# Attention pipeline: finer signalling of weighted probabilities to the tensor engine, and a new order of vector-engine work in the third attention step

A Trainium2 kernel in raw Bass, reviewed for correctness before it was run.

## The reference

~~~python
import math
import jax, jax.numpy as jnp
from jax import lax
import numpy as np
D_MODEL = 1024
BATCH = 1
SEQ = 512
DEPTH = 2
MEM_LEN = 256
D_FF = 2816
D_CONV = 512
CONV_WIDTH = 31
D_SGU = 512
SGU_GROUPS = 4
SGU_CHUNK = 128
SGU_GROUP_DIM = D_SGU // SGU_GROUPS
NSA_HEADS = 8
NSA_KV_GROUPS = 2
NSA_HEADS_PER_GROUP = NSA_HEADS // NSA_KV_GROUPS
NSA_HEAD_DIM = 64
CMP_LEN = 32
CMP_STRIDE = 16
SEL_BLOCK = 64
TOP_N = 16
WINDOW = 512
Q_BLOCK = 128
X_HEADS = 4
X_HEAD_DIM = 128
N_BRANCHES = 3
NEG_INF = -1e30
FORCE_SCORE = 1e4
EPS = 1e-6
COLS_CONV = 2 * D_CONV
COLS_SGU = 2 * D_SGU
COLS_Q = NSA_HEADS * NSA_HEAD_DIM
COLS_KV = 3 * 2 * NSA_KV_GROUPS * NSA_HEAD_DIM
COLS_NSA_GATE = NSA_HEADS * 3
COLS_MERGE = N_BRANCHES * D_MODEL
IN_COLS = COLS_CONV + COLS_SGU + COLS_Q + COLS_KV + COLS_NSA_GATE + COLS_MERGE
SPLITS = [COLS_CONV,
          COLS_CONV + COLS_SGU,
          COLS_CONV + COLS_SGU + COLS_Q,
          COLS_CONV + COLS_SGU + COLS_Q + COLS_KV,
          COLS_CONV + COLS_SGU + COLS_Q + COLS_KV + COLS_NSA_GATE]
kernel_name = 'hybrid_conv_sgu_nsa_macaron_block'
def _rms_norm(x, g):
    xf = x.astype(jnp.float32)
    y = xf * lax.rsqrt(jnp.mean(xf * xf, axis=-1, keepdims=True) + EPS)
    return (y * g.astype(jnp.float32)).astype(x.dtype)
def _layer_norm(x, g, b):
    xf = x.astype(jnp.float32)
    mu = jnp.mean(xf, axis=-1, keepdims=True)
    var = jnp.mean(jnp.square(xf - mu), axis=-1, keepdims=True)
    y = (xf - mu) * lax.rsqrt(var + EPS)
    return (y * g.astype(jnp.float32) + b.astype(jnp.float32)).astype(x.dtype)
def _masked_softmax(s, mask):
    return jax.nn.softmax(jnp.where(mask, s, NEG_INF), axis=-1)
def _alibi_slopes(n):
    return jnp.asarray(2.0 ** (-8.0 * np.arange(1, n + 1) / n), dtype=jnp.float32)
def _swiglu(x, wi, wo):
    a, b = jnp.split(x @ wi, 2, axis=-1)
    return (jax.nn.silu(a) * b) @ wo
def _conv_module(z, w, bias, ln_g, ln_b):
    a, g = jnp.split(z, 2, axis=-1)
    h = a * jax.nn.sigmoid(g)
    h = lax.conv_general_dilated(h, w[:, None, :], window_strides=(1,),
                                 padding=[(CONV_WIDTH - 1, 0)],
                                 dimension_numbers=('NWC', 'WIO', 'NWC'),
                                 feature_group_count=D_CONV) + bias
    return jax.nn.silu(_layer_norm(h, ln_g, ln_b))
def _spatial_gating(z, norm_g, ws, b):
    B, T = z.shape[0], z.shape[1]
    u, v = jnp.split(jax.nn.gelu(z), 2, axis=-1)
    v = _rms_norm(v, norm_g).reshape(B, T // SGU_CHUNK, SGU_CHUNK, SGU_GROUPS, SGU_GROUP_DIM)
    mixed = jnp.einsum('gts,bcsgk->bctgk', jnp.tril(ws), v) + b.T[None, None, :, :, None]
    return u * mixed.reshape(B, T, D_SGU)
def _compress(x, idx, pe, w1, w2):
    B, G = x.shape[0], x.shape[2]
    blocks = x[:, idx] + pe[:, None, :]
    blocks = jnp.swapaxes(blocks, 2, 3).reshape(B, idx.shape[0], G, -1)
    return jax.nn.silu(blocks @ w1) @ w2
def _nsa(q, kv, gate_logits, q_g, k_g, cmp_pe, cmp_w1, cmp_w2):
    B, T = q.shape[0], q.shape[1]
    G, HG, dh = NSA_KV_GROUPS, NSA_HEADS_PER_GROUP, NSA_HEAD_DIM
    scale = 1.0 / math.sqrt(dh)
    slopes = _alibi_slopes(NSA_HEADS).reshape(G, HG)
    q = _rms_norm(q.reshape(B, T, G, HG, dh), q_g)
    kv = kv.reshape(B, T, 6, G, dh)
    k_cmp, v_cmp, k_sel, v_sel, k_win, v_win = (kv[:, :, i] for i in range(6))
    k_sel = _rms_norm(k_sel, k_g[1])
    k_win = _rms_norm(k_win, k_g[2])
    n_cmp = (T - CMP_LEN) // CMP_STRIDE + 1
    cmp_start = CMP_STRIDE * jnp.arange(n_cmp)
    cmp_idx = cmp_start[:, None] + jnp.arange(CMP_LEN)[None, :]
    cmp_end = cmp_start + CMP_LEN - 1
    kc = _rms_norm(_compress(k_cmp, cmp_idx, cmp_pe[0], cmp_w1[0], cmp_w2[0]), k_g[0])
    vc = _compress(v_cmp, cmp_idx, cmp_pe[1], cmp_w1[1], cmp_w2[1])
    n_sel = T // SEL_BLOCK
    n_top = min(TOP_N, n_sel)
    sel_start = SEL_BLOCK * jnp.arange(n_sel)
    overlap = ((cmp_start[:, None] < sel_start[None, :] + SEL_BLOCK)
               & (cmp_end[:, None] >= sel_start[None, :])).astype(jnp.float32)
    kb = k_sel.reshape(B, n_sel, SEL_BLOCK, G, dh).transpose(0, 3, 1, 2, 4)
    vb = v_sel.reshape(B, n_sel, SEL_BLOCK, G, dh).transpose(0, 3, 1, 2, 4)
    kp = jnp.pad(k_win, ((0, 0), (WINDOW, 0), (0, 0), (0, 0)))
    vp = jnp.pad(v_win, ((0, 0), (WINDOW, 0), (0, 0), (0, 0)))
    n_qb = T // Q_BLOCK
    qb = q.reshape(B, n_qb, Q_BLOCK, G, HG, dh).transpose(1, 0, 2, 3, 4, 5)
    gb = jax.nn.sigmoid(gate_logits).reshape(B, n_qb, Q_BLOCK, G, HG, 3).transpose(1, 0, 2, 3, 4, 5)
    gather = jax.vmap(jax.vmap(lambda blocks, ix: blocks[ix]))
    def block_fn(args):
        c, qc, gc = args
        t = c * Q_BLOCK + jnp.arange(Q_BLOCK)
        d_c = t[:, None] - cmp_end[None, :]
        m_c = d_c >= 0
        s_c = (jnp.einsum('bqghd,bngd->bghqn', qc, kc).astype(jnp.float32) * scale
               - slopes[:, :, None, None] * d_c.astype(jnp.float32))
        p_c = _masked_softmax(s_c, m_c) * m_c
        o_c = jnp.einsum('bghqn,bngd->bqghd', p_c.astype(vc.dtype), vc)
        imp = jnp.einsum('bghqn,nj->bgqj', p_c, overlap)
        cur = t // SEL_BLOCK
        j = jnp.arange(n_sel)
        forced = (j[None, :] == 0) | (j[None, :] == cur[:, None]) | (j[None, :] == cur[:, None] - 1)
        imp = jnp.where(sel_start[None, :] <= t[:, None], jnp.where(forced, FORCE_SCORE, imp), NEG_INF)
        top_val, top_idx = lax.top_k(imp, n_top)
        ks = gather(kb, top_idx)
        vs = gather(vb, top_idx)
        pos = top_idx[..., None] * SEL_BLOCK + jnp.arange(SEL_BLOCK)
        d_s = t[None, None, :, None, None] - pos
        m_s = (top_val > 0.5 * NEG_INF)[..., None] & (d_s >= 0)
        s_s = (jnp.einsum('bqghd,bgqnkd->bghqnk', qc, ks).astype(jnp.float32) * scale
               - slopes[:, :, None, None, None] * d_s[:, :, None].astype(jnp.float32))
        s_s = s_s.reshape(B, G, HG, Q_BLOCK, n_top * SEL_BLOCK)
        m_s = m_s.reshape(B, G, 1, Q_BLOCK, n_top * SEL_BLOCK)
        p_s = _masked_softmax(s_s, m_s)
        o_s = jnp.einsum('bghqm,bgqmd->bqghd', p_s.astype(vs.dtype),
                         vs.reshape(B, G, Q_BLOCK, n_top * SEL_BLOCK, dh))
        kw = lax.dynamic_slice_in_dim(kp, c * Q_BLOCK, Q_BLOCK + WINDOW, axis=1)
        vw = lax.dynamic_slice_in_dim(vp, c * Q_BLOCK, Q_BLOCK + WINDOW, axis=1)
        s_pos = c * Q_BLOCK - WINDOW + jnp.arange(Q_BLOCK + WINDOW)
        d_w = t[:, None] - s_pos[None, :]
        m_w = (d_w >= 0) & (d_w < WINDOW) & (s_pos[None, :] >= 0)
        s_w = (jnp.einsum('bqghd,bsgd->bghqs', qc, kw).astype(jnp.float32) * scale
               - slopes[:, :, None, None] * d_w.astype(jnp.float32))
        p_w = _masked_softmax(s_w, m_w)
        o_w = jnp.einsum('bghqs,bsgd->bqghd', p_w.astype(vw.dtype), vw)
        return gc[..., 0:1] * o_c + gc[..., 1:2] * o_s + gc[..., 2:3] * o_w
    out = lax.map(block_fn, (jnp.arange(n_qb), qb, gb))
    return out.transpose(1, 0, 2, 3, 4, 5).reshape(B, T, NSA_HEADS * dh)
def _memory_cross_attention(h, mem_n, wq, wkv, q_g, k_g, wo):
    B, T = h.shape[0], h.shape[1]
    M = mem_n.shape[1]
    q = _rms_norm((h @ wq).reshape(B, T, X_HEADS, X_HEAD_DIM), q_g)
    k, v = jnp.split(mem_n @ wkv, 2, axis=-1)
    k = _rms_norm(k.reshape(B, M, X_HEADS, X_HEAD_DIM), k_g)
    v = v.reshape(B, M, X_HEADS, X_HEAD_DIM)
    s = jnp.einsum('bthd,bmhd->bhtm', q, k).astype(jnp.float32) / math.sqrt(X_HEAD_DIM)
    p = jax.nn.softmax(s, axis=-1)
    o = jnp.einsum('bhtm,bmhd->bthd', p.astype(v.dtype), v)
    return o.reshape(B, T, X_HEADS * X_HEAD_DIM) @ wo
def setup_inputs(seed: int = 0) -> dict:
    key = jax.random.key(seed)
    ks = list(jax.random.split(key, 40))
    L = DEPTH
    dh = NSA_HEAD_DIM
    def nrm(shape, scale):
        return jax.random.normal(ks.pop(), shape, jnp.float32) * scale
    def gain(shape):
        return 1.0 + nrm(shape, 0.02)
    return {
        'x': nrm((BATCH, SEQ, D_MODEL), 1.0),
        'mem': nrm((BATCH, MEM_LEN, D_MODEL), 1.0),
        'norm_ffn1': gain((L, D_MODEL)),
        'ffn1_wi': nrm((L, D_MODEL, 2 * D_FF), D_MODEL ** -0.5),
        'ffn1_wo': nrm((L, D_FF, D_MODEL), D_FF ** -0.5),
        'norm_mix': gain((L, D_MODEL)),
        'w_in': nrm((L, D_MODEL, IN_COLS), D_MODEL ** -0.5),
        'conv_w': nrm((L, CONV_WIDTH, D_CONV), CONV_WIDTH ** -0.5),
        'conv_b': nrm((L, D_CONV), 0.02),
        'conv_ln_g': gain((L, D_CONV)),
        'conv_ln_b': nrm((L, D_CONV), 0.02),
        'conv_out': nrm((L, D_CONV, D_MODEL), D_CONV ** -0.5),
        'sgu_norm': gain((L, D_SGU)),
        'sgu_ws': nrm((L, SGU_GROUPS, SGU_CHUNK, SGU_CHUNK), SGU_CHUNK ** -0.5),
        'sgu_b': nrm((L, SGU_GROUPS, SGU_CHUNK), 0.02),
        'sgu_out': nrm((L, D_SGU, D_MODEL), D_SGU ** -0.5),
        'nsa_q_norm': gain((L, dh)),
        'nsa_k_norm': gain((L, 3, dh)),
        'cmp_pe': nrm((L, 2, CMP_LEN, dh), 0.1),
        'cmp_w1': nrm((L, 2, CMP_LEN * dh, dh), (CMP_LEN * dh) ** -0.5),
        'cmp_w2': nrm((L, 2, dh, dh), dh ** -0.5),
        'nsa_out': nrm((L, NSA_HEADS * dh, D_MODEL), (NSA_HEADS * dh) ** -0.5),
        'w_out': nrm((L, D_MODEL, D_MODEL), D_MODEL ** -0.5),
        'norm_xattn': gain((L, D_MODEL)),
        'mem_norm': gain((L, D_MODEL)),
        'xq': nrm((L, D_MODEL, X_HEADS * X_HEAD_DIM), D_MODEL ** -0.5),
        'xkv': nrm((L, D_MODEL, 2 * X_HEADS * X_HEAD_DIM), D_MODEL ** -0.5),
        'xq_norm': gain((L, X_HEAD_DIM)),
        'xk_norm': gain((L, X_HEAD_DIM)),
        'xo': nrm((L, X_HEADS * X_HEAD_DIM, D_MODEL), (X_HEADS * X_HEAD_DIM) ** -0.5),
        'norm_ffn2': gain((L, D_MODEL)),
        'ffn2_wi': nrm((L, D_MODEL, 2 * D_FF), D_MODEL ** -0.5),
        'ffn2_wo': nrm((L, D_FF, D_MODEL), D_FF ** -0.5),
    }
def reference(x, mem, norm_ffn1, ffn1_wi, ffn1_wo, norm_mix, w_in,
              conv_w, conv_b, conv_ln_g, conv_ln_b, conv_out,
              sgu_norm, sgu_ws, sgu_b, sgu_out,
              nsa_q_norm, nsa_k_norm, cmp_pe, cmp_w1, cmp_w2, nsa_out,
              w_out, norm_xattn, mem_norm, xq, xkv, xq_norm, xk_norm, xo,
              norm_ffn2, ffn2_wi, ffn2_wo):
    h = x
    for l in range(DEPTH):
        h = h + 0.5 * _swiglu(_rms_norm(h, norm_ffn1[l]), ffn1_wi[l], ffn1_wo[l])
        n = _rms_norm(h, norm_mix[l])
        z = n @ w_in[l]
        z_conv, z_sgu, z_q, z_kv, z_ngate, z_merge = jnp.split(z, SPLITS, axis=-1)
        y_a = _conv_module(z_conv, conv_w[l], conv_b[l], conv_ln_g[l], conv_ln_b[l]) @ conv_out[l]
        y_b = _spatial_gating(z_sgu, sgu_norm[l], sgu_ws[l], sgu_b[l]) @ sgu_out[l]
        y_c = _nsa(z_q, z_kv, z_ngate, nsa_q_norm[l], nsa_k_norm[l],
                   cmp_pe[l], cmp_w1[l], cmp_w2[l]) @ nsa_out[l]
        g_a, g_b, g_c = jnp.split(jax.nn.sigmoid(z_merge), N_BRANCHES, axis=-1)
        h = h + (g_a * y_a + g_b * y_b + g_c * y_c) @ w_out[l]
        h = h + _memory_cross_attention(_rms_norm(h, norm_xattn[l]), _rms_norm(mem, mem_norm[l]),
                                        xq[l], xkv[l], xq_norm[l], xk_norm[l], xo[l])
        h = h + 0.5 * _swiglu(_rms_norm(h, norm_ffn2[l]), ffn2_wi[l], ffn2_wo[l])
    return h
_drawn_inputs = setup_inputs
def setup_inputs(seed=0):
    import zlib
    import numpy as np
    out = dict(_drawn_inputs(seed))
    spreads = {}
    factors = {'norm_ffn1': 4.579,
     'norm_mix': 3.71,
     'conv_b': 3.375,
     'conv_ln_g': 5.616,
     'conv_ln_b': 6.84,
     'sgu_norm': 8.0,
     'sgu_b': 6.235,
     'nsa_q_norm': 8.0,
     'nsa_k_norm': 8.0,
     'norm_xattn': 8.0,
     'mem_norm': 8.0,
     'xq_norm': 8.0,
     'xk_norm': 8.0,
     'norm_ffn2': 5.43}
    for name, (base, spread) in spreads.items():
        noise = np.random.default_rng([zlib.crc32(name.encode()), seed]).standard_normal(out[name].shape)
        drawn = base * np.exp(spread * noise) if base else spread * noise
        out[name] = __import__('jax').numpy.asarray(drawn.astype(out[name].dtype))
    for name, factor in factors.items():
        out[name] = (out[name] * factor).astype(out[name].dtype)
    return out
~~~

## The kernel before

This version passed the check below.

Parts that the change does not touch are left out, as marked.

~~~python
from contextlib import ExitStack
import concourse.bass as bass
from concourse import mybir
F32 = mybir.dt.float32
F32R = mybir.dt.float32r
I32 = mybir.dt.int32
BF16 = mybir.dt.bfloat16
ALU = mybir.AluOpType
ACT = mybir.ActivationFunctionType
AX_X = mybir.AxisListType.X
P = 128
EPS = 1e-6
NEG = -1e30
def trunk(nc, x, mem, norm_ffn1, ffn1_wi, ffn1_wo, norm_mix, w_in, conv_w, conv_b, conv_ln_g,
          conv_ln_b, conv_out, sgu_norm, sgu_ws, sgu_b, sgu_out, nsa_q_norm, nsa_k_norm, cmp_pe,
          cmp_w1, cmp_w2, nsa_out, w_out, norm_xattn, mem_norm, xq, xkv, xq_norm, xk_norm, xo,
          norm_ffn2, ffn2_wi, ffn2_wo, out):
    _, T, D = x.shape
    L = norm_ffn1.shape[0]
    M = mem.shape[1]
    F = ffn1_wo.shape[1]
    CONV_W, DC = conv_w.shape[1:]
    GROUPS, CHUNK = sgu_b.shape[1:]
    DS = sgu_norm.shape[1]
    DH = nsa_q_norm.shape[1]
    XDH = xq_norm.shape[1]
    CMP_LEN = cmp_pe.shape[2]
    HEADS = nsa_out.shape[1] // DH
    KVG = 2
    CMP_STRIDE = CMP_LEN // 2
    NCMP = (T - CMP_LEN) // CMP_STRIDE + 1
    assert T == 512 and D == 1024 and DC == 512 and DS == 512 and CHUNK == P and GROUPS == 4
    assert DH == 64 and HEADS == 8 and XDH == P and M == 256 and F % P == 0 and NCMP == 31
    KD = D // P
    KB = DC // P
    TT = T // P
    FT = F // P
    C_SGU, C_Q = 2 * DC, 2 * DC + 2 * DS
    C_KV = C_Q + HEADS * DH
    C_NG = C_KV + 6 * KVG * DH
    C_MG = C_NG + 3 * HEADS
    PAIRS = HEADS // KVG
    NG = 3 * HEADS
    slope = [2.0 ** (-8.0 * (h + 1) / HEADS) for h in range(HEADS)]
    CH = [8, 8, FT - 16]
    FFN = 2 * FT + 3 * KD
    U_MIX = FFN
    U_CONV = U_MIX
    U_KV = U_CONV + 8
    U_Q0 = U_KV + 6
    U_SGU = U_Q0 + 1
    U_Q1 = U_SGU + 8
    U_NG = U_Q1 + 1
    U_QP2 = U_NG + 2
    U_G = U_QP2 + 2
    U_XK = U_G + 48
    U_WO = U_XK + 4
    U_XQ = U_WO + 8
    U_XV = U_XQ + 4
    U_XO = U_XV + 4
    U_F2 = U_XO + 4
    U = U_F2 + FFN
    assert U % 4 == 0
    ctx = ExitStack()
    with ctx:
        def sb(name, shape, dt=F32):
            return ctx.enter_context(nc.sbuf_tensor(name, shape, dt))
# ... lines 68 to 79 left out
        VW = DH + 1
        vtok = sb("vtok", [P, 4, 4 * VW])
        prob = sb("prob", [P, 6 * T])
        CR = 32
# ... lines 84 to 120 left out
        wc = sb("wc", [P, TT, KVG])
        g8 = sb("g8", [P, PAIRS + 1])
        islope = sb("islope", [P, PAIRS])
        mst = sb("mst", [P, 2])
        exp_table = sb("exp_table", [P, 1])
        NP_ROWS = 94
        NPAR = NP_ROWS + 4 * CONV_W
# ... lines 128 to 130 left out
        TP = T + CONV_W - 1
        cin = convb[:, 0:4 * TP].rearrange("p (j t) -> p j t", j=4)
        cacc = convb[:, 4 * TP:4 * TP + 4 * T].rearrange("p (j t) -> p j t", j=4)
        HL = CMP_LEN // 2
# ... lines 135 to 160 left out
        P_CB, P_LG, P_LB, P_SG = 40, 44, 48, 52
        P_XQ, P_XK, P_NQ, P_NK, P_PE, P_CW = 56, 57, 58, 59, 62, NP_ROWS
        def col(c, rows=slice(0, P)):
            return par[rows, c:c + 1]
        pg = ctx.enter_context(nc.psum_tensor("pg", [P, 4, T], F32))
        pA = ctx.enter_context(nc.psum_tensor("pA", [P, 4, T], F32))
# ... lines 167 to 172 left out
        NSTAT = 16
        COLS = (3, 0, 2, 1)
        NS = PAIRS * TT
        RING = 2
# ... lines 177 to 182 left out
        def entries(s):
            c = COLS[s % TT]
            return [(2, 0)][s % TT:] + [(b, k) for b in range(2) for k in range(c + 1)]
        def groups(s):
            n, first = len(entries(s)), int(s % TT == 0)
            return [entries(s)[0:1]][s % TT:] + [entries(s)[i:i + 2] for i in range(first, n, 2)]
        EXTRA = {3: "q2", 4: "mean", 6: "var", 10: "q3"}
        EXTRA_AT = {3: 4, 4: 4, 6: 5, 10: 3}
        order, seq = ["q1"], []
        for i in range(1, NS + 1):
            for g in range(len(groups(i - 1))):
                order.append((i - 1, g))
                seq.append((i - 1, g))
            if i in EXTRA:
                order.append(EXTRA[i])
        TURN_AT = {1: (0,), 2: (0, 3), 3: (0, 3, 6), 5: (0, 3, 6, 10, 12)}
        VALUE_AT = {1: {8: (0,)}, 2: {8: (0, 1)}, 3: {8: (0, 1), 11: (2,)},
                    5: {8: (0, 1), 14: (2, 3), 17: (4,)}}
        STEP = {key: n for n, key in enumerate(order)}
        GRP = {key: n for n, key in enumerate(seq)}
        NSTEP, NGRP = len(STEP), len(GRP)
        def last_group(s):
            return s, len(groups(s)) - 1
        slots = []
        for i in range(NS):
            if i == 0:
                slots.append("c0")
            slots += [(i, 0), (i, 1)]
            if i % TT == TT - 1 and i // TT + 1 < PAIRS:
                slots.append(f"c{i // TT + 1}")
        SLOT = {key: n for n, key in enumerate(slots)}
        NSC = len(SLOT)
# ... lines 215 to 224 left out
        XSTEP = {key: n for n, key in enumerate(
# ... lines 226 to 230 left out
        def sig(name, per_layer, lead=0):
            rises[name] = (per_layer, lead)
            return ctx.enter_context(nc.semaphore(name))
        def risen(s, layer, n):
            per_layer, lead = rises[s.name]
            return layer * per_layer + (lead + n)
        landed = [sig(f"landed{i}", 32 * (U // 2)) for i in range(2)]
        split_h = sig("split_h", U)
        split_l = sig("split_l", U, 2)
        unit_mm = sig("unit_mm", U, 4)
        evac = sig("evac", U, 8)
        gx_h = sig("gx_h", 4 * KD)
        gx_l = sig("gx_l", 4 * KD)
        sq_done = sig("sq_done", 4 * KD)
        sq_used = sig("sq_used", 4 * KD, 2)
        stat_in = sig("stat_in", NSTAT - 1)
        stat_mm = sig("stat_mm", 9)
        stat_rt = sig("stat_rt", 9)
        rs_ok = sig("rs_ok", 1)
        rs_mm = sig("rs_mm", 1)
        rs_in = sig("rs_in", 1)
        silu = sig("silu", 2 * FT)
        hid_h = sig("hid_h", 2 * FT)
        hid_l = sig("hid_l", 2 * FT)
        small = sig("small", 16 * 13)
        memld = sig("memld", 16 * 1)
        kv_in = sig("kv_in", 1)
        kvx_in = sig("kvx_in", 16 * 8)
        blk_in = sig("blk_in", 1)
        cmp1 = sig("cmp1", 1)
        cmp_act = sig("cmp_act", 1)
        cmp2 = sig("cmp2", 1)
        ws_tr = sig("ws_tr", 1)
        v_mm = sig("v_mm", TT - 1)
        v_sum = sig("v_sum", 1)
        v_tr = sig("v_tr", 2)
        t_free = sig("t_free", 4)
        ng_in = sig("ng_in", 1)
        ng_sig = sig("ng_sig", 1)
        ng_tr = sig("ng_tr", 1)
        conv_sig = sig("conv_sig", 4)
        cin_in = sig("cin_in", 1)
        conv_in = sig("conv_in", 1)
        gelu = sig("gelu", 4)
        vn = sig("vn", 1)
        sg_mm = sig("sg_mm", TT)
        sg_out = sig("sg_out", TT)
        ln_sc = sig("ln_sc", 4)
        br_h = sig("br_h", 8)
        br_l = sig("br_l", 8)
        mg_sig = sig("mg_sig", 24)
        s_mm = sig("s_mm", NSC)
        s_out = sig("s_out", NSC)
        p_exp = sig("p_exp", 2 * NS)
        c_nb = sig("c_nb", PAIRS)
        c_exp = sig("c_exp", PAIRS)
        wt_in = sig("wt_in", NS)
        p_in = sig("p_in", NS)
        p_in_dve = sig("p_in_dve", NS // 2)
        c_in = sig("c_in", PAIRS)
        st_mm = sig("st_mm", NSTEP)
        st_out = sig("st_out", NSTEP)
        pv = sig("pv", NGRP)
        o_st = sig("o_st", 1)
        mid_rt = sig("mid_rt", 4)
        c_h = sig("c_h", PAIRS)
        c_l = sig("c_l", PAIRS)
        m_h = sig("m_h", 8)
        m_in = sig("m_in", 8)
        m_l = sig("m_l", 8)
        mem_st = sig("mem_st", 1)
        mem_sc = sig("mem_sc", 1)
        mem_tr = sig("mem_tr", 4)
        mem_h = sig("mem_h", 4)
        mem_l = sig("mem_l", 4)
        xv_mm = sig("xv_mm", 1)
        x_sq = sig("x_sq", 4)
        xs_mm = sig("xs_mm", 4)
        xst_mm = sig("xst_mm", len(XSTEP))
        xst_out = sig("xst_out", len(XSTEP))
        x_b = sig("x_b", 4)
        x_exp = sig("x_exp", 4)
        x_p = sig("x_p", 4)
        xpv = sig("xpv", 4)
        xo_h = sig("xo_h", 4)
        xo_l = sig("xo_l", 4)
        xo_mm = sig("xo_mm", 4)
        xo_ev = sig("xo_ev", 4)
        par_in = sig("par_in", 1)
        cw_tr = sig("cw_tr", 1)
        q_ok = sig("q_ok", PAIRS)
        xk_ok = sig("xk_ok", 2)
        consts = ctx.enter_context(nc.semaphore("consts"))
        pro_ld = [ctx.enter_context(nc.semaphore(f"pro_ld{i}")) for i in range(2)]
        pro_gain = ctx.enter_context(nc.semaphore("pro_gain"))
        gain_tr = ctx.enter_context(nc.semaphore("gain_tr"))
        gain_in = ctx.enter_context(nc.semaphore("gain_in"))
        par_tr = ctx.enter_context(nc.semaphore("par_tr"))
        pro_par = ctx.enter_context(nc.semaphore("pro_par"))
        pro_tr = ctx.enter_context(nc.semaphore("pro_tr"))
        pro_cp = ctx.enter_context(nc.semaphore("pro_cp"))
        fin_tr = ctx.enter_context(nc.semaphore("fin_tr"))
        fin0_tr = sig("fin0_tr", 0)
        fin0_cp = sig("fin0_cp", 0)
        fin_act = ctx.enter_context(nc.semaphore("fin_act"))
        fin_dve = ctx.enter_context(nc.semaphore("fin_dve"))
        FIN = (fin_act, fin_act, fin_dve, fin_act)
        def fin_count(n):
            return FIN[:n + 1].count(FIN[n])
        stored = ctx.enter_context(nc.semaphore("stored"))
        pconst = ctx.enter_context(nc.semaphore("pconst"))
        def first_bank(k):
            return pg[:, k - 3, :] if 4 <= k < 7 else pA[:, k % 4 if k < 4 else 0, :]
        block = ctx.enter_context(nc.Block())
        BR = {"B": 4, "A": 0, "C": 4}
        CT = 0
        BRANCH = (1, 0, 2)
# ... lines 348 to 599 left out
        def _(pe):
# ... lines 601 to 620 left out
            def by_token(l, u0, done, xh, xl, tiles=TT, behind=(), between=None):
                for i in range(4):
                    u = u0 + i
                    pe.wait_ge(split_l, risen(split_l, l, u + 1))
                    for a in range(tiles):
# ... lines 626 to 629 left out
                        for h in range(2):
# ... lines 631 to 633 left out
                            for x_, w_ in ((xh, high), (xl, high), (xh, low)):
                                last = mm(o, x_[:, k, at], w_, start=(k == 0 and x_ is xh and w_ is high),
                                          stop=(k == KD - 1 and w_ is low))
                                if h == 1 and w_ is low:
                                    if a == tiles - 1:
                                        last.then_inc(unit_mm, 1)
                                    elif i == 3:
                                        last.then_inc(done, 1)
                                if between:
# ... lines 643 to 724 left out
            for l in range(L):
# ... lines 726 to 777 left out
                         behind=(compressed, key_norm, lambda: stat(l, 5, bdon)))
                for j in range(4, 8):
                    unit(l, U_SGU + j, 0, KD, gH, gL)
                unit(l, U_Q1, 0, KD, gH, gL)
                for i in range(2):
                    unit(l, U_NG + i, 0, 4, lambda k: gxH[:, 4 * i + k, :],
                         lambda k: gxL[:, 4 * i + k, :])
                def gates_turned():
                    pe.wait_ge(t_free, risen(t_free, l, 3))
                    pe.wait_ge(ng_sig, risen(ng_sig, l, 1))
                    for a in range(TT):
                        last = turn(pT[:, a * P:(a + 1) * P], hb[:, a * P:(a + 1) * P])
                    last.then_inc(ng_tr, 1)
                def mixed(c):
                    if c == 0:
                        pe.wait_ge(vn, risen(vn, l, 1))
                        pe.wait_ge(stat_rt, risen(stat_rt, l, 6))
                    if c:
                        pe.wait_ge(sg_out, risen(sg_out, l, c))
                    for g in range(GROUPS):
                        last = mm(pO[:, g * P:(g + 1) * P], vG[:, c, g * P:(g + 1) * P],
                                  wsT[:, g, :], start=True, stop=True)
                    last.then_inc(sg_mm, 1)
                def scores(key):
                    q = SLOT[key]
                    if q:
                        pe.wait_ge(s_out, risen(s_out, l, q))
                    if isinstance(key, str):
                        j = int(key[1:])
                        pe.wait_ge(q_ok, risen(q_ok, l, j + 1))
                        for c in range(TT):
                            for e in range(KVG):
                                h = slice(e * DH, (e + 1) * DH)
                                last = mm(pS[:, e, 32 * c:32 * c + NCMP],
                                          qT[h, j, c * P:(c + 1) * P], kcn[h, 0:NCMP],
                                          start=True, stop=True)
                    else:
                        s, b = key
                        j, c = pair_col(s)
                        n = (c + 1) * P
                        for e in range(KVG):
                            h = slice(e * DH, (e + 1) * DH)
                            last = mm(pS[:, e, 0:n], qT[h, j, c * P:(c + 1) * P], kT[h, b, 0:n],
                                      start=True, stop=True)
                    last.then_inc(s_mm, 1)
                def t_bank(key):
                    n = STEP[key]
                    if n:
                        pe.wait_ge(st_out, risen(st_out, l, n))
                    else:
                        pe.wait_ge(t_free, risen(t_free, l, 4))
                    return pT
                def turned(s, g):
                    j, c = pair_col(s)
                    bank = t_bank((s, g))
                    pe.wait_ge(p_in, risen(p_in, l, s + 1))
                    if s >= NS // 2:
                        pe.wait_ge(p_in_dve, risen(p_in_dve, l, s - NS // 2 + 1))
                    for x, (b, k) in enumerate(groups(s)[g]):
                        if b == 2:
                            pe.wait_ge(c_in, risen(c_in, l, j + 1))
                            for c in range(TT):
                                last = turn(bank[0:2 * CR, c * P:(c + 1) * P],
                                            pc[:, j % 2, c, :, :].rearrange("p e n -> p (e n)"))
                            continue
                        for e in range(KVG):
                            at = slice((2 * x + e) * P, (2 * x + e + 1) * P)
                            last = turn(bank[:, at], probs(s)[:, b, e, k * P:(k + 1) * P])
                    last.then_inc(st_mm, 1)
                def values(s, g):
                    j, c = pair_col(s)
                    n = GRP[s, g]
                    pe.wait_ge(st_out, risen(st_out, l, STEP[s, g] + 1))
                    if n == 0:
                        pe.wait_ge(sg_out, risen(sg_out, l, TT))
                    elif s % TT == 0 and g == 0:
                        if j == 1:
                            pe.wait_ge(o_st, risen(o_st, l, 1))
                        else:
                            pe.wait_ge(c_l, risen(c_l, l, j))
                    for x, (b, k) in enumerate(groups(s)[g]):
                        for e in range(KVG):
                            h = slice(e * DH, (e + 1) * DH)
                            if b == 2:
                                r = slice(e * CR, e * CR + NCMP)
                                last = mm(pO[h, :], vcs[r, e, 0:DH], pt[r, n % RING, 0:T],
                                          start=True, stop=False)
                                continue
                            at = slice((2 * x + e) * P, (2 * x + e + 1) * P)
                            last = mm(pO[h, c * P:(c + 1) * P], vt[:, k, 2 * b + e, 0:DH],
                                      pt[:, n % RING, at], start=False,
                                      stop=(s % TT == TT - 1 and (b, k) == entries(s)[-1]))
                    last.then_inc(pv, 1)
                def middle(key, s):
                    bank = t_bank(key)
                    pe.wait_ge(stat_in, risen(stat_in, l, s))
                    weights = bdon if key in ("q1", "q2", "q3") else ones
                    mm(bank[:, :], weights[:, :], sacc[:, :], start=True, stop=True)\
                        .then_inc(st_mm, 1)
                def gate(n, between=None):
                    unit(l, gate_unit(n), 0, KD, gH, gL, between=between)
                def branch(n, between=None):
                    br = "BAC"[n // 8]
                    def ready(k):
                        if br == "C":
                            pe.wait_ge(c_l, risen(c_l, l, k + 1))
                        else:
                            pe.wait_ge(br_l, risen(br_l, l, (0 if br == "B" else 4) + k + 1))
                    unit(l, branch_unit_of(n), 0, KB, lambda k: hH[:, BR[br] + k, :],
                         lambda k: hL[:, BR[br] + k, :], before=ready if n % 8 == 0 else None,
                         between=between)
                def opening(p):
# ... lines 890 to 901 left out
                def attention(i, p):
                    n = len(groups(i - 1))
                    if p in TURN_AT[n]:
                        turned(i - 1, TURN_AT[n].index(p))
                    elif i in EXTRA and p == 3 * EXTRA_AT[i]:
                        middle(EXTRA[i], {"q2": 8, "mean": 9, "var": 10, "q3": 11}[EXTRA[i]])
                    elif p in (1, 8):
                        if i < NS:
                            scores((i, p // 8))
                    elif p == 16:
                        if i % TT == TT - 1 and f"c{i // TT + 1}" in SLOT:
                            scores(f"c{i // TT + 1}")
# ... lines 914 to 992 left out
                def x_values(h):
                    if h >= 2:
                        pe.wait_ge(xo_l, risen(xo_l, l, h - 1))
                    elif h == 1:
                        pe.wait_ge(x_exp, risen(x_exp, l, 4))
                    for a in range(2):
# ... lines 999 to 1085 left out
        def _(act):
# ... lines 1087 to 1089 left out
            def split(l, u, i=0):
                s, n = u % 2, rows_of(u)
                act.wait_ge(landed[s], risen(landed[s], l, 32 * (u // 2 + 1) + 64 * i))
                if u in (U_F2, U_F2 + 1):
                    act.wait_ge(xo_mm, risen(xo_mm, l, 2 * (u - U_F2) + 2))
                elif u == U_F2 + 2:
                    act.wait_ge(unit_mm, risen(unit_mm, l, U_XO + 2))
                else:
# ... lines 1098 to 1106 left out
            def norm(l, n, gain, dst, u0, late=False, lead=0, held=False):
                def high(k):
                    if u0 == U_XO and k < 4:
                        act.wait_ge(xo_ev, risen(xo_ev, l, k + 1))
                    elif u0 == U_XO:
                        act.wait_ge(evac, risen(evac, l, u0 + k - 3))
                    else:
# ... lines 1114 to 1118 left out
                for k in range(KD):
                    if u0 == U_XO:
                        if k == 6:
                            ahead(l, U_XO + 3)
                    elif not held or k < KD - 1:
                        ahead(l, u0 + k + lead)
                    if held and k >= 4:
# ... lines 1126 to 1176 left out
            def first_kept(k):
                act.wait_ge(gx_l, k + 1)
                kept = copy(xT[:, k, :], first_bank(k))
                if k == 0:
                    kept.then_inc(pro_cp, 1)
                elif 4 <= k < 7:
                    kept.then_inc(evac, 1)
            for k in range(4):
# ... lines 1185 to 1200 left out
            for l in range(L):
# ... lines 1202 to 1234 left out
                    if j == 3:
                        root(l, 5, rv, 1.0 / DH)
                act.wait_ge(rs_in, risen(rs_in, l, 1))
                for a in range(TT):
                    if a < TT - 1:
                        act.wait_ge(v_mm, risen(v_mm, l, a + 1))
                    else:
                        act.wait_ge(unit_mm, risen(unit_mm, l, U_SGU + 4))
                    act.activation(vG[:, a, :], pg[:, (U_SGU + a) % 4, :], ACT.Gelu_apprx_tanh,
                                   scale=rsN[:, a:a + 1]).then_inc(evac, 1)
                ahead(l, U_SGU + 4)
                for j in range(4, 8):
                    if j > 4:
                        ahead(l, U_SGU + j)
                    if j == 4:
                        act.drain()
                        for a in range(TT):
                            act.activation(sq[:, a % 2, :], vG[:, a, :], ACT.Square,
                                           accum_out=vss[:, a:a + 1])
                            if a % 2:
                                act.drain()
                        act.activation(vss[:, :], vss[:, :], ACT.Sqrt, bias=eps[:, 0:1],
                                       scale=1.0 / DS).then_inc(v_sum, 1)
                    act.wait_ge(evac, risen(evac, l, U_SGU + j + 1))
                    act.activation(uG[:, j - 4, :], tb[:, j % 2, :],
                                   ACT.Gelu_apprx_tanh).then_inc(gelu, 1)
                ahead(l, U_Q1)
                ahead(l, U_NG)
                ahead(l, U_NG + 1)
                def merge_gate(n):
                    t = tb[:, n % 2, :]
                    act.wait_ge(evac, risen(evac, l, gate_unit(n) + 1))
                    act.activation(t, t, ACT.Tanh, scale=0.5).then_inc(mg_sig, 1)
                def exps_c(j):
                    act.wait_ge(c_nb, risen(c_nb, l, j + 1))
                    for e in range(KVG):
                        t = pc[:, j % 2, :, e, 0:NCMP]
                        last = act.activation(t, t, ACT.Exp, scale=slope[j + 4 * e])
                    last.then_inc(c_exp, 1)
                def exps(s, b):
                    j, c = pair_col(s)
                    n = (c + 1) * P
                    act.wait_ge(s_out, risen(s_out, l, SLOT[s, b] + 1))
                    for e in range(KVG):
                        t = probs(s)[:, b, e, 0:n]
                        act.activation(t, t, ACT.Exp, bias=nb[:, s % 2, b, e:e + 1], scale=-1.0,
                                       accum_out=dn[:, s % 2, b, e:e + 1])
                    act.drain().then_inc(p_exp, 1)
                def weighted(s):
                    n = (pair_col(s)[1] + 1) * P
                    act.wait_ge(wt_in, risen(wt_in, l, s + 1))
                    for b in range(2 if s < NS // 2 else 1):
                        for e in range(KVG):
                            t = probs(s)[:, b, e, 0:n]
                            last = copy(t, t, scale=wv[:, s % 2, b, e:e + 1])
                    last.then_inc(p_in, 1)
                def turned_out(s, g):
                    n = GRP[s, g]
                    act.wait_ge(st_mm, risen(st_mm, l, STEP[s, g] + 1))
                    if n >= RING:
                        act.wait_ge(pv, risen(pv, l, n - RING + 1))
                    rows = 2 * CR if s % TT == 0 and g == 0 else P
                    copy(pt[0:rows, n % RING, :], pT[0:rows, :]).then_inc(st_out, 1)
                def pair_high(j):
                    if j == 0:
                        copy(hH[:, BR["C"], :], qT[:, 0, :]).then_inc(c_h, 1)
                        return
                    act.wait_ge(pv, risen(pv, l, GRP[last_group(TT * j + TT - 1)] + 1))
                    copy(hH[:, BR["C"] + j, :], pO).then_inc(c_h, 1)
                def conv_high(k):
                    copy(hH[:, BR["A"] + k, :], cacc[:, k, :]).then_inc(br_h, 1)
                def mid_root(i):
                    act.wait_ge(st_out, risen(st_out, l, STEP[EXTRA[i]] + 1))
                    act.activation(rv[:, :], rv[:, :], ACT.Sqrt).then_inc(mid_rt, 1)
                ahead(l, U_QP2)
                act.wait_ge(ng_in, risen(ng_in, l, 1))
                act.activation(hb, sr, ACT.Tanh, scale=0.5).then_inc(ng_sig, 1)
                ahead(l, U_QP2 + 1)
                exps_c(0)
                ahead(l, gate_unit(0))
                exps(0, 0)
                act.wait_ge(st_out, risen(st_out, l, STEP["q1"] + 1))
                act.activation(rv[:, :], rv[:, :], ACT.Sqrt).then_inc(mid_rt, 1)
                act.activation(exp_table[:, :], eps[:, 0:1], ACT.Exp)
                exps(0, 1)
                act.wait_ge(sg_out, risen(sg_out, l, TT))
                for k in range(KB):
                    if k == 2:
                        weighted(0)
                    copy(hH[:, BR["B"] + k, :], uG[:, k, :]).then_inc(br_h, 1)
                turned_out(0, 0)
                merge_gate(0)
                ahead(l, gate_unit(1))
                for i in range(1, NS + 1):
                    n = len(groups(i - 1))
                    if i == 5:
                        act.wait_ge(pv, risen(pv, l, GRP[last_group(3)] + 1))
                        copy(qT[:, 0, :], pO).then_inc(o_st, 1)
                        act.drain()
                    if i in (7, 9):
                        turned_out(i - 1, 0)
                    if i == 7:
                        mid_root(6)
                    if i == 9:
                        act.wait_ge(unit_mm, risen(unit_mm, l, branch_unit_of(7) + 1))
                        pair_high(0)
                        pair_high(1)
                    if i == 13:
                        pair_high(2)
                    ahead(l, branch_unit_of(i - 1))
                    if i not in (1, 7, 8, 9):
# ... lines 1346 to 1493 left out
        def _(dve):
# ... lines 1495 to 1540 left out
            def ffn(l, u, f, last_norm):
                ft = 0
                for ch, n in enumerate(CH):
# ... lines 1544 to 1575 left out
                    ft += n
            for j in range(PAIRS):
                for e in range(KVG):
                    dve.memset(islope[e * DH:(e + 1) * DH, j:j + 1],
# ... lines 1580 to 1599 left out
            def gains():
                TS(g8[:, 0:PAIRS], islope[:, :], col(P_NQ), None, ALU.mult)
                TS(g8[:, PAIRS:PAIRS + 1], col(P_XQ), col(P_XK), float(XDH) ** -0.5, ALU.mult,
                   ALU.mult)
            def par_of(n):
# ... lines 1605 to 1608 left out
            for l in range(L):
# ... lines 1610 to 1742 left out
                def mixed(c):
# ... lines 1744 to 1748 left out
                    TTt(uc, uc, t.rearrange("p (g t) -> p g t", g=4), ALU.mult)\
                        .then_inc(sg_out, 1)
                def maxes_c(j):
                    t = pc[:, j % 2, :, :, 0:NCMP]
                    if j >= 2:
# ... lines 1754 to 1767 left out
                def weigh_c(j):
# ... lines 1769 to 1775 left out
                    g = bass.AP(tensor=g.tensor, offset=g.offset,
                                ap=[g.ap[0], [NG, TT], [3 * PAIRS, KVG]])
                    TTt(wc[:, :, :], wc[:, :, :], g, ALU.mult)
                    dve.drain()
# ... lines 1780 to 1797 left out
                def weigh(s):
# ... lines 1799 to 1803 left out
                    g = bass.AP(tensor=g.tensor, offset=g.offset,
                                ap=[g.ap[0], [1, 2], [3 * PAIRS, KVG]])
                    TTt(wv[:, s % 2, :, :], wv[:, s % 2, :, :], g, ALU.mult).then_inc(wt_in, 1)
                    if s >= NS // 2:
# ... lines 1808 to 1832 left out
                def pair_low(j):
                    dve.wait_ge(c_h, risen(c_h, l, j + 1))
                    TTt(hL[:, BR["C"] + j, :], qT[:, 0, :] if j == 0 else pO,
                        hH[:, BR["C"] + j, :].bitcast(F32), ALU.subtract).then_inc(c_l, 1)
                def middle_out(key):
                    dve.wait_ge(st_mm, risen(st_mm, l, STEP[key] + 1))
                    if key == "mean":
# ... lines 1840 to 1844 left out
                mixed(0)
                maxes_c(0)
                squares(qT[:, 1, :])
                scaled(qT[:, 2, :], l, U_QP2)
# ... lines 1849 to 1855 left out
                maxes(0, 0)
                middle_out("q1")
                mixed(2)
                scaled(qT[:, 3, :], l, U_QP2 + 1)
# ... lines 1860 to 1874 left out
                def centred(k):
                    TTt(cacc[:, k, :], cacc[:, k, :], sil, ALU.add)
                def squared(k):
                    dve.drain()
                    TTt(sacc[:, :] if k == 0 else hb, cacc[:, k, :], cacc[:, k, :], ALU.mult)
                    dve.drain()
                    if k:
                        TTt(sacc[:, :], sacc[:, :], hb, ALU.add)
                for i in range(1, NS + 1):
                    if i == 9:
                        pair_low(0)
                        pair_low(1)
                    if i == 13:
                        pair_low(2)
                    if i < NS:
                        maxes(i, 0)
                    if i == 11:
                        late_pair(3)
                    gate(i)
                    if i <= 3:
                        conv((2, 1, 2)[i - 1])
                    if i == 5:
                        centred(0)
                        centred(1)
                    if i == 6:
                        squared(2)
                    if i == 7:
                        dve.wait_ge(mid_rt, risen(mid_rt, l, 3))
                        dve.reciprocal(rv[:, :], rv[:, :])
                        dve.drain()
                        for k in range(KB):
                            TTt(cacc[:, k, :], cacc[:, k, :], rv[:, :], ALU.mult)\
                                .then_inc(ln_sc, 1)
                    if i == 8:
                        low("A", 4, (0,))
                    if i < NS:
                        maxes(i, 1)
                    if i == 8:
                        low("A", 4, (1,))
                    branch(i - 1)
                    if i == 5:
                        centred(2)
                        centred(3)
                    if i == 6:
                        squared(3)
                        stat_given(None)
                    if i == 10:
                        middle_out(EXTRA[i])
                    if i < NS:
                        if i % TT == 0:
                            weigh_c(i // TT)
                        weigh(i)
                    if i == 1:
                        conv(2)
                    if i < NS:
                        if i % TT == TT - 1 and i // TT + 1 < PAIRS:
                            maxes_c(i // TT + 1)
                    if i in (3, 4, 6):
                        middle_out(EXTRA[i])
                    if i == 8:
                        low("A", 4, (2, 3))
                    if i == 1:
                        squares(qT[:, 2, :])
                    if i == 2:
                        late_pair(1)
                    if i == 4:
                        late_pair(2)
                    if i == 3:
                        conv(KB * CONV_W)
                        dve.wait_ge(conv_in, risen(conv_in, l, 1))
                        TTt(sacc[:, :], cacc[:, 0, :], cacc[:, 1, :], ALU.add)
                        dve.drain()
                        for k in (2, 3):
                            TTt(sacc[:, :], sacc[:, :], cacc[:, k, :], ALU.add)
                            dve.drain()
                        stat_given(None)
                    if i == 5:
                        squared(0)
                        squared(1)
                    if i == 9:
                        squares(qT[:, 3, :])
                def merged_low(m):
                    dve.wait_ge(m_h, risen(m_h, l, m + 1))
                    TTt(merged_tile(hL, gxL, m), mrg[:, m, :],
                        merged_tile(hH, gxH, m).bitcast(F32), ALU.subtract).then_inc(m_l, 1)
                def memory_low(i):
                    bank = pA[:, i, :]
                    dve.wait_ge(mem_h, risen(mem_h, l, i + 1))
                    for k in range(2):
                        kk = 2 * i + k
                        last = STT(memL[:, kk, :], bank[:, k * M:(k + 1) * M], col(G_MEM + kk),
                                   memH[:, kk, :].bitcast(F32), ALU.mult, ALU.subtract)
                    last.then_inc(mem_l, 1)
                pair_low(3)
                for m in range(8):
                    if NS + 1 + m < 24:
                        gate(NS + 1 + m)
                    if m == 7:
                        for i in range(4):
                            memory_low(i)
                    branch(NS + m)
                    if m == 4:
                        for k in range(4):
                            merged_low(k)
                    if m == 4:
                        dve.wait_ge(mem_st, risen(mem_st, l, 1))
                        dve.reciprocal(mst[:, :], mst[:, :])
                        dve.drain()
                        for a in range(2):
                            last = TS(memn[:, a, :], memn[:, a, :], mst[:, a:a + 1], None, ALU.mult)
                        last.then_inc(mem_sc, 1)
                for h in range(4):
                    bank = ready(l, U_XK + h)
                    dve.tensor_copy(kx[:, h, :], bank[:, 0:M]).then_inc(evac, 1)
                    if h == 1:
                        squares(kT[:, 0, :])
                    if h == 2:
                        merged_low(4)
                for m in range(5, 8):
                    merged_low(m)
                normed(l, 12, kT[:, 0, :], g8[:, PAIRS:PAIRS + 1])
                dve.drain().then_inc(xk_ok, 1)
                squares(kT[:, 1, :])
                normed(l, 13, kT[:, 1, :], g8[:, PAIRS:PAIRS + 1])
                dve.drain().then_inc(xk_ok, 1)
                norm(l, 2, lambda k: xnorm_tile(hH, k), lambda k: xnorm_tile(hL, k), G_X,
                     residual(l, U_WO, 0.5), held=True)
                def x_query(h):
                    bank = ready(l, U_XQ + h)
                    dve.tensor_copy(qT[:, h, :], bank).then_inc(evac, 1)
                def x_mean(h):
                    dve.wait_ge(xst_mm, risen(xst_mm, l, XSTEP["z", h] + 1))
# ... lines 2007 to 2085 left out
_INS = ['x', 'mem', 'norm_ffn1', 'ffn1_wi', 'ffn1_wo', 'norm_mix', 'w_in', 'conv_w', 'conv_b',
# ... lines 2087 to 2089 left out
def kernel(**inputs):
# ... lines 2091 to 2096 left out
    for name in _INS:
        a = np.ascontiguousarray(inputs[name])
        arrays[f"in_{name}"] = a
        args.append(nc.dram_tensor(f"in_{name}", a.shape, mybir.dt.from_np(a.dtype),
                                   kind="ExternalInput").ap())
    shape = arrays["in_x"].shape
    args.append(nc.dram_tensor("out_y", shape, F32, kind="ExternalOutput").ap())
# ... lines 2104 to 2107 left out
~~~

## The change

The tensor engine should start transposing a step's probabilities as soon as the half it needs has been weighted. The scalar engine therefore raises `p_in` once per half, and `turned` waits only for the halves its group reads; the compressed-branch group relies on `c_in` alone. In the third step the vector engine finishes the convolution and hands over the mean statistic first. It then evacuates the "q2" statistic and the next pair's compressed scores.

~~~diff
--- before.py
+++ after.py
@@ -284,9 +284,9 @@
         p_exp = sig("p_exp", 2 * NS)
         c_nb = sig("c_nb", PAIRS)
         c_exp = sig("c_exp", PAIRS)
         wt_in = sig("wt_in", NS)
-        p_in = sig("p_in", NS)
+        p_in = sig("p_in", NS + NS // 2)
         p_in_dve = sig("p_in_dve", NS // 2)
         c_in = sig("c_in", PAIRS)
         st_mm = sig("st_mm", NSTEP)
         st_out = sig("st_out", NSTEP)
@@ -829,10 +829,14 @@
                     return pT
                 def turned(s, g):
                     j, c = pair_col(s)
                     bank = t_bank((s, g))
-                    pe.wait_ge(p_in, risen(p_in, l, s + 1))
-                    if s >= NS // 2:
+                    bs = [b for b, k in groups(s)[g]]
+                    if s < NS // 2 and bs[-1] < 2:
+                        pe.wait_ge(p_in, risen(p_in, l, 2 * s + bs[-1] + 1))
+                    elif bs[0] == 0:
+                        pe.wait_ge(p_in, risen(p_in, l, NS // 2 + s + 1))
+                    if s >= NS // 2 and bs[-1] == 1:
                         pe.wait_ge(p_in_dve, risen(p_in_dve, l, s - NS // 2 + 1))
                     for x, (b, k) in enumerate(groups(s)[g]):
                         if b == 2:
                             pe.wait_ge(c_in, risen(c_in, l, j + 1))
@@ -1286,9 +1290,9 @@
                     for b in range(2 if s < NS // 2 else 1):
                         for e in range(KVG):
                             t = probs(s)[:, b, e, 0:n]
                             last = copy(t, t, scale=wv[:, s % 2, b, e:e + 1])
-                    last.then_inc(p_in, 1)
+                        last.then_inc(p_in, 1)
                 def turned_out(s, g):
                     n = GRP[s, g]
                     act.wait_ge(st_mm, risen(st_mm, l, STEP[s, g] + 1))
                     if n >= RING:
@@ -1926,11 +1930,11 @@
                         weigh(i)
                     if i == 1:
                         conv(2)
                     if i < NS:
-                        if i % TT == TT - 1 and i // TT + 1 < PAIRS:
+                        if i % TT == TT - 1 and i // TT + 1 < PAIRS and i != 3:
                             maxes_c(i // TT + 1)
-                    if i in (3, 4, 6):
+                    if i in (4, 6):
                         middle_out(EXTRA[i])
                     if i == 8:
                         low("A", 4, (2, 3))
                     if i == 1:
@@ -1947,8 +1951,10 @@
                         for k in (2, 3):
                             TTt(sacc[:, :], sacc[:, :], cacc[:, k, :], ALU.add)
                             dve.drain()
                         stat_given(None)
+                        middle_out(EXTRA[i])
+                        maxes_c(1)
                     if i == 5:
                         squared(0)
                         squared(1)
                     if i == 9:
~~~

## The check

The check is the build for the chip, then a run in the instruction-level simulator with its race detector on. The run must end, and the outputs must be finite and agree with the reference within bounds. The ways it can end:

A. it passes
B. a data race: two accesses to the same memory (SBUF, PSUM or DRAM) that nothing orders, a PSUM bank conflict among them
C. a semaphore race: a wait that different increments can meet, or an increment or clear that is not ordered with a wait and can change what the wait sees
D. deadlock or hang: instructions wait on each other for ever, whether the build finds the cycle, the simulator stops, or the run times out
E. NaN or inf turns up in an output or on the way
F. wrong values: finite, but they differ from the reference by more than the check allows
G. a read of memory that was never written or still holds another tile's data, or an access out of bounds
H. the build refuses the kernel: no space, an operand or instruction that the hardware rules do not allow, or a check of the builder such as low-precision accumulation
I. the chip stops the program with an error

## The review, before the run

**`p_in` counts.** `weighted(s)` now signals inside the `b` loop, giving two rises for s = 0..7 and one for s = 8..15. That is 16 + 8 = 24 per layer, and `sig("p_in", NS + NS // 2)` is 24, so `risen` has the right base in layer 1. For s < 8, half b is ready at 2s + b + 1, which is the wait. For s ≥ 8 the wait is 8 + s + 1, so s = 8 needs 17 and s = 15 needs 24. ACT alone is seen to raise it, in program order.

**Groups against waits.**
- Column 3 gives `[2] [0,0] [0,0] [1,1] [1,1]`.
- Column 0 gives `[0,1]`.
- Column 2 gives `[0,0] [0,1] [1,1]`.
- Column 1 gives `[0,0] [1,1]`.

For s < 8 the mixed group waits for `bs[-1]` = 1, which also covers half 0. For s ≥ 8 the mixed group takes both waits. A `[1,1]` group takes `p_in_dve`, with `p_in` already passed by an earlier group of that step. PE may now read half 0 while half 1 is being scaled, but those are different addresses of `probs(s)`.

**Compressed group without `p_in`.** It reads only `pc`, ordered by `c_in`. `pT` is ordered by `t_bank`, `pt` by `pv`, and `pO` by `sg_out`, `o_st` or `c_l`. None of these used `p_in`.

**Reuse of `probs`.** A step's last group still follows both halves' waits on PE, so a later writer ordered by that step's last transpose stays ordered after ACT's scaling.

**`sacc`, the place of least trust.** The mean sum `TTt(sacc[:, :], cacc[:, 0, :], cacc[:, 1, :], ALU.add)` overwrites what `middle("q2", 8)` reads. The `st_mm` wait in `middle_out("q2")` used to come before it and now comes after, so another order is needed.
- PE issues q2 at p = 12 of attention step 3, before `scores("c1")` at p = 16.
- Point 16 cannot lie in gate 3. It waits for `s_out` of (3,1), and DVE does `maxes(3, 1)` only after `gate(3)`, so the old kernel would have hung.
- The points, up to 17, therefore appear to span gate 3 and branch 2, with q2 inside or before branch 2.
- DVE's `branch(2)` must wait for that unit's `unit_mm` before reading its PSUM. The Trainium skill's TensorE page says matmuls complete in program order, so this rise implies q2's read of `sacc` is over.

The write is ordered, though by a longer path than before.

**Step order and `st_out`.** The next user of `pT` is `turned(3, 0)` in step 4, which waits for q2's `st_out`. PE needs no transpose bank between q2 and the end of step 3. ACT and DVE both raise `st_out`, but `t_bank` makes the steps serial.

**Slots.** DVE still raises `s_out` as (3,1), c1, (4,0). `maxes_c(1)` runs exactly once, because `i != 3` excludes the old call; pairs 2 and 3 keep theirs at 7 and 11. "q2" is likewise evacuated once, since `i in (4, 6)` drops 3.

**Hang.** Before the moved calls DVE now needs the rest of the convolution and `conv_in`. The visible part of that work needs neither q2's evacuation nor c1. PE can stall at p = 0 of step 4 until DVE gets there; previously it would have stalled at p = 8, waiting for (4,0). ACT waits in `mid_root(3)` or `exps_c(1)` without holding anything DVE visibly needs. The residual risk is the unseen producer of `conv_in`, if it depended on a weight split that ACT does later.

**Other buffers.** `rv` was last used by `late_pair(1)` at step 2; after q2's evacuation it is next used by `mid_root(3)` on ACT and then by `late_pair(2)` at step 4. `pc[:, 1]` has its first use of the layer here. If q2 lies inside or before branch 2, `stat_in` goes from 8 to 9 only after PE has passed its wait for 8.

**Numerics, shapes, space.** These are unchanged: same operations, tensors and number of semaphores. A `p_in` wait in omitted code would be off, but none is visible.

Chances: A 85, B 5, C 2, D 5, E 0.5, F 1, G 0.5, H 0.5, I 0.5.

Forecast: A.

## The result

The version failed with a data race.

~~~text
RaceCondition: Single-core race (core 0)
WRITE(sacc) without proper synchronization with prior op READ(sacc) which is PE instruction #2588, but this WRITE is only synchronized with PE instructions through #2571.
Prior Instruction I-5261 :  PE Matmult wait:S[stat_in]>=8 out=[dt.float32@pA_set+1024:[[2048, 128], [1, 512]]] in=[dt.float32@sacc_set:[[512, 128], [1, 512]], dt.float32@bdon_set:[[128, 128], [1, 128]]] start_tensor_calc=True stop_tensor_calc=True tile_size=(128, 128) tile_position=(0, 0)  update:S[st_mm]++1
Current Instruction I-17684 : DVE TensorTensor wait:S[conv_in]>=1 out=[dt.float32@sacc_set:[[512, 128], [1, 512]]] in=[dt.float32@convb_set+2168:[[4216, 128], [1, 512]], dt.float32@convb_set+2680:[[4216, 128], [1, 512]]] op=AluOpType.add 
~~~

## The repair

A later version passed the same check. Against the failing version:

~~~diff
--- before.py
+++ after.py
@@ -1939,26 +1939,26 @@
                         low("A", 4, (2, 3))
                     if i == 1:
                         squares(qT[:, 2, :])
                     if i == 2:
                         late_pair(1)
                     if i == 4:
                         late_pair(2)
                     if i == 3:
                         conv(KB * CONV_W)
+                        middle_out(EXTRA[i])
                         dve.wait_ge(conv_in, risen(conv_in, l, 1))
                         TTt(sacc[:, :], cacc[:, 0, :], cacc[:, 1, :], ALU.add)
                         dve.drain()
                         for k in (2, 3):
                             TTt(sacc[:, :], sacc[:, :], cacc[:, k, :], ALU.add)
                             dve.drain()
                         stat_given(None)
-                        middle_out(EXTRA[i])
                         maxes_c(1)
                     if i == 5:
                         squared(0)
                         squared(1)
                     if i == 9:
                         squares(qT[:, 3, :])
                 def merged_low(m):
                     dve.wait_ge(m_h, risen(m_h, l, m + 1))
                     TTt(merged_tile(hL, gxL, m), mrg[:, m, :],
~~~

## Which parts matter

Each of these was run through the same check:

- only the part of the repair at lines 1948 to 1948 (from `dve.wait_ge(conv_in, risen(conv_in, l, 1))`) of the failing version: failed with a data race ("PsumBankConflict: PSUM bank conflict (core 0): DVE READ(pA) and the earlier PE WRITE(pA) both use PSUM bank 6, partitions 0-31, and nothing orders them: the earlier instruction is PE instruction #2612 and engine DVE is only synchronized with PE instructions through #2588. Two engines may not access one 2048-byte PSUM bank within the same 32-partition quadrant at the same time, reads included and whether or not their bytes overlap (here partitions 0-127 on PE and 0-127 on DVE): the bank is one single-ported RAM per partition and the hardware does not arbi")
- only the part of the repair at lines 1955 to 1955 (from `middle_out(EXTRA[i])`) of the failing version: failed with a data race, as before

## Why

**The buffer.** `sacc` carries one statistic after another. On PE, `middle("q2", 8)` reads it through `mm(bank[:, :], weights[:, :], sacc[:, :], start=True, stop=True)`. In its third trip DVE then fills it with the convolution sum, beginning with `TTt(sacc[:, :], cacc[:, 0, :], cacc[:, 1, :], ALU.add)`. The sum may start only after PE has finished reading.

**The edge that was lost.** Before the change, `middle_out("q2")` ran earlier in that trip. Its `dve.wait_ge(st_mm, risen(st_mm, l, STEP[key] + 1))` waits for the increment that the q2 matmul raises.

Counting `order`: `q1` is 0, step 0 has five groups (1 to 5), step 1 has one (6), step 2 has three (7 to 9), and `q2` is 10. In layer 0 the wait is therefore `st_mm` ≥ 11. It guards the evacuation of `pT`, and it also kept the later write of `sacc` behind q2's read.

The change moved the call below the whole sum and `stat_given(None)`. The write kept only `dve.wait_ge(conv_in, ...)` and whatever DVE had waited for earlier. `conv_in` did not imply q2.

**The message.** The prior instruction waits for `stat_in` ≥ 8, reads `sacc` and `bdon`, writes the third bank of `pA` and raises `st_mm`. In layer 0 that is `middle("q2", 8)`, and it is PE #2588. The writer carries `wait:S[conv_in]>=1` and reads two 512-column pieces of `convb`, so it is the first add. DVE was known to be past PE only through #2571, which is 17 short of q2. Nothing stopped the write from landing before or during the read.

**The repair.** Inserting `middle_out(EXTRA[i])` right after `conv(KB * CONV_W)` puts the `st_mm` wait ahead of the write again. This cures the ordering and does not merely silence the check: DVE cannot reach the add until the matmul that reads `sacc` has completed.

The run with the insertion alone confirms this. The `sacc` race is no longer reported, and DVE is now synchronised through #2588, which is q2 itself.

That run still fails because q2 is then evacuated twice. After the first call the next user of `pT` in `order` is group (3, 0). The second call waits for a count that has already been met and reads the bank while PE may be writing it. The tool reports a DVE read of `pA` in bank 6 against PE #2612, which fits that group. Deleting the old call is needed for this reason.

Deleting alone leaves the first race as before, since no wait for q2 then precedes the write. Both lines are required, and only the insertion answers the original message.

**Unrelated lines.** The per-half `p_in` increments, the new waits in `turned`, and `maxes_c(1)` after the convolution all stay in the passing version unchanged.

**Not settled.** The printed lines do not show which PE instruction #2571 is, or which unit's matmuls surround q2. The message shows that none of DVE's earlier waits reached q2, whatever wait `branch(2)` makes included. Whether the simulated schedule really overlapped the two accesses, and how wrong the values would have been, was not run.

## On a chip

It could do harm: the Trainium skill's architecture page says the engines run in parallel, synchronise only through semaphores, and that unsynchronised access to the same memory is a real hazard. If DVE got ahead, PE would sum convolution data in place of the squares meant for q2, giving a wrong root-mean-square with no error. Whether the timing would permit it in practice is not shown.

## The review in hindsight

The review named the right buffer, called it the place of least trust, and saw that the `st_mm` wait "used to come before it and now comes after". It went wrong in closing the suspicion: "The points, up to 17, therefore appear to span gate 3 and branch 2, with q2 inside or before branch 2."

That step ruled out one placement, point 16 inside gate 3, and took one of the remaining ones as fact. A span that puts q2 after the end of branch 2 was never considered, although it passes the same no-hang test. The body of `unit` and the loop that hands out the points are left out, so the printed code does not place p = 12 against the end of branch 2. The message rules out the review's placement: if DVE's `branch(2)` waits for its unit as the review says, that unit ends before q2. In-order completion of matmuls is true, but it helps only if the awaited matmul is issued after q2.

The visible code gave strong ground for B, though not proof. DVE's only printed wait for q2 had moved behind the write, and the one wait left next to the write was for `conv_in`. A substitute order resting on "appear to" left far more than 5 percent for B. The conclusions on the `p_in` counts and the group waits agree with the passing version, which keeps them.

## What to carry to other kernels

When a wait or an evacuation is moved later in an engine's program, list every write it used to precede, not just the buffer it names: a wait for a matmul's output also proves that this matmul has finished reading its inputs. For each such write, look for another wait on an increment raised by the reader itself, or by a later instruction whose completion is known to imply the reader's, and if that cannot be shown, count the write as unordered. When moving a call back, remove the other copy too, since a second evacuation meets an old count and can read a bank that has already been handed on.
